# A change to a kernel

A Trainium2 kernel in Tile. Each change is traced through the code before it is run; then its result is given, and at the end why.

## The inputs

From the reference program:

~~~python
D_MODEL = 1024
BATCH = 1
SEQ = 256
DEPTH = 1
GRID_W = 64
CTX_LEN = 256
HEAD_DIM = 64
A_HEADS = 8
A_KV_HEADS = 2
A_GROUP = A_HEADS // A_KV_HEADS
A_WIDTH = A_HEADS * HEAD_DIM
B_HEADS = 4
B_V_DIM = 2 * HEAD_DIM
B_WIDTH = B_HEADS * B_V_DIM
N_BRANCH = 2
A_Q_COLS = A_HEADS * HEAD_DIM
A_KV_COLS = A_KV_HEADS * HEAD_DIM
B_QK_COLS = B_HEADS * 2 * HEAD_DIM
IN_SPLIT = [A_Q_COLS, A_KV_COLS, A_KV_COLS, B_QK_COLS, B_QK_COLS, B_WIDTH, D_MODEL, D_MODEL]
IN_COLS = sum(IN_SPLIT)
IN_OFFSETS = [int(v) for v in np.cumsum(IN_SPLIT)[:-1]]
ROPE_THETA = 10000.0
AXIS_PAIRS = HEAD_DIM // 4
Q_BLOCK = 128
N_EXPERTS = 32
TOP_K = 4
D_EXPERT = D_MODEL
SWIGLU_LIMIT = 7.0
SWIGLU_ALPHA = 1.702
MOE_BLOCK = 128
N_MOD = 6
EPS = 1e-6
SUBLN_EPS = 1e-5
N_HEADS_SB = 8
N_HEADS_FOX = 8
N_HEADS_MOBA = 8
BRANCH_WIDTH = 8 * HEAD_DIM
N_BRANCH_2 = 3
D_FF = 4 * D_MODEL
MOBA_BLOCK = 256
MOBA_TOPK = 3
MOBA_Q_CHUNK = 32
RMS_EPS = 1e-6
NEG_INF = -1e30
FORGET_BIAS_INIT = 2.0
def setup_inputs(seed=0):
    out = dict(first_inputs(seed))
    for name, value in second_inputs(seed + 1).items():
        if name != "x":
            out[name + "_2"] = value
    return out
def setup_inputs(seed=0):
    import zlib
    import numpy as np
    out = dict(_drawn_inputs(seed))
    spreads = {}
    factors = {'norm_attn': 4.557,
     'q_norm_a': 8.0,
     'k_norm_a': 8.0,
     'q_norm_b': 6.902,
     'k_norm_b': 7.443,
     'lambda_q1': 4.374,
     'lambda_q2': 181.104,
     'lambda_k2': 4.676,
     'subln_b': 3.871,
     'router_b': 3.994,
     'b_gate': 8.0,
     'b_up': 8.0,
     'b_down': 8.0,
     'norm_mix_2': 4.473,
     'norm_mlp_2': 9.299,
     'norm_final_2': 19.997}
    for name, (base, spread) in spreads.items():
        noise = np.random.default_rng([zlib.crc32(name.encode()), seed]).standard_normal(out[name].shape)
        drawn = base * np.exp(spread * noise) if base else spread * noise
        out[name] = __import__('jax').numpy.asarray(drawn.astype(out[name].dtype))
    for name, factor in factors.items():
        out[name] = (out[name] * factor).astype(out[name].dtype)
    return out
~~~

## The kernel

This version passes the check below. Parts that the changes do not touch are left out, as marked.

~~~python
from contextlib import ExitStack
import numpy as np
import concourse.bass as bass
import concourse.tile as tile
from concourse import mybir
F32 = mybir.dt.float32
F32R = mybir.dt.float32r
BF = mybir.dt.bfloat16
I32 = mybir.dt.int32
U32 = mybir.dt.uint32
AF = mybir.ActivationFunctionType
OP = mybir.AluOpType
AX = mybir.AxisListType
PSUM = bass.MemoryType.PSUM
D = 1024
T = 256
NE = 32
CAP = 64
NPAIR = NE // 2
# ... lines 20 to 40 left out
    after = (p[:, None] > p[None, :]).astype(np.float32)
# ... lines 42 to 64 left out
def build(tc, I, out, dbg=None, stop=None):
# ... lines 66 to 68 left out
    def pool(name, bufs=1, st=None, **kw):
# ... lines 70 to 77 left out
    def at(name):
# ... lines 79 to 82 left out
    whp = pool("whp", bufs=3)
# ... lines 84 to 87 left out
    sl = {k: I[k][0] for k in (
        "x", "ctx", "w_ada", "w_in", "w_oa", "w_ob", "w_out", "router_w", "w_gate", "w_up", "w_down",
        "b_gate", "b_up", "b_down", "w_in_2", "w_branch_2", "w_out_2", "w_up_2", "w_down_2")}
# ... lines 91 to 107 left out
    ada_src = [sl["w_ada"][:, 2048 * g:2048 * g + 2048].rearrange("(k p) n -> p k n", p=128) for g in range(3)]
# ... lines 109 to 114 left out
    def add_oab(key, c0):
        oa, ob = sl["w_oa"], sl["w_ob"]
# ... lines 117 to 124 left out
    def add_first(s):
        for kk in range(4):
            src = sl["w_ada"][256 * kk:256 * kk + 256, 0:2048].rearrange("(k p) (f h n) -> p k f h n", p=128, f=2, h=2)
# ... lines 128 to 133 left out
    qa_src = feat(sl["w_in"], 0, 512)
    add(("qa", 0), qa_src[:, 0:4])
    add(("kva", 0), feat(sl["w_in"], 512, 256))
    add_first(1)
    add(("qa", 1), qa_src[:, 4:8])
    add_cols("kb", sl["w_in"], 1280, (1, 1))
    add_cols("qb", sl["w_in"], 768, (1, 1))
    add_cols("vb", sl["w_in"], 1792, (1, 1))
    for c in range(4):
        add_cols(("g1", c), sl["w_in"], 2304 + 512 * c, ((1, 1), (2, 2), (2, 1), (1, 0))[c])
# ... lines 144 to 146 left out
    add_cols(("wo", 0), sl["w_out"], 0)
    add_cols(("wo", 1), sl["w_out"], 512)
    def add_exp(nm, p, h):
        for jh in range(2):
            for ab in range(2):
                add((nm, p, h, jh, ab), feat(sl["w_" + nm][2 * p + ab], 512 * h, 512)[:, 4 * jh:4 * jh + 4])
    for p in range(NPAIR + 1):
        if p < NPAIR:
# ... lines 155 to 159 left out
        if p < NPAIR:
            add_exp("gate", p, 1)
            add_exp("up", p, 1)
    for n, c0 in (("a", 0), ("b", 1536), ("c", 3080)):
        add_cols(("k2", n), sl["w_in_2"], c0 + 512)
        add_cols(("q2", n), sl["w_in_2"], c0)
        add_cols(("v2", n), sl["w_in_2"], c0 + 1024)
    for n in range(3):
        for h in range(2):
            add_cols(("g2", n, h), sl["w_in_2"], 4616 + 1024 * n + 512 * h)
        add_rows(("br", n), sl["w_branch_2"][n], 0)
    add_cols(("wo2", 0), sl["w_out_2"], 0)
    add_cols(("wo2", 1), sl["w_out_2"], 512)
    for c in range(9):
        if c < 8:
            add_cols(("fu", c), sl["w_up_2"], 512 * c)
        if c > 0:
            add_rows(("fd", c - 1), sl["w_down_2"], 512 * (c - 1))
    nxt = [0]
    live = {}
# ... lines 180 to 235 left out
            wl = whp.tile([128, 1024], F32, name="wl", tag="wl")
# ... lines 237 to 321 left out
    x_sb = keep.tile([128, 2, D], F32, name="x_sb")
# ... lines 323 to 326 left out
    gm_b = keep.tile([128, D], F32, name="gm_b")
# ... lines 328 to 332 left out
    b3 = {nm: keep.tile([96, D], BF, name=nm + "3") for nm in ("b_gate", "b_up")}
# ... lines 334 to 340 left out
    def part_rstd(parts, out=None):
        ss = small.tile([128, 2], F32, name="ss", tag="ss")
        V.tensor_tensor(ss, parts[:, :, 0], parts[:, :, 1], op=OP.add)
        return rsqrt(ss, 2, 1.0 / D, 1e-6, out)
# ... lines 345 to 356 left out
    def row_rstd(src):
# ... lines 358 to 361 left out
        return rsqrt(ss, 2, 1.0 / D, 1e-6)
# ... lines 363 to 386 left out
    def body():
# ... lines 388 to 397 left out
        nc.sync.dma_start(out=x_sb, in_=sl["x"].rearrange("(t p) d -> p t d", p=128))
# ... lines 399 to 406 left out
        nc.sync.dma_start(out=xc, in_=sl["ctx"].rearrange("(t p) d -> p t d", p=128))
# ... lines 408 to 507 left out
        ga_b = p1.tile([128, D], F32, name="ga_b")
# ... lines 509 to 678 left out
        def attend_b():
# ... lines 680 to 694 left out
            def trans(u):
# ... lines 696 to 700 left out
                at_ = pp.tile([128, 4, 128], F32, name="at", tag="pt")
# ... lines 702 to 791 left out
        at("proj")
# ... lines 793 to 809 left out
        nc.scalar.dma_start(out=rw, in_=sl["router_w"].rearrange("(j p) n -> p j n", p=128))
        nc.scalar.dma_start(out=rbr, in_=I["router_b"])
        for nm in ("b_gate", "b_up"):
            o = b3[nm]
            t = big("bt")
            u = t[:, 1024:].bitcast(BF)[:96, :D]
            t = t[:96, :D]
            for k in range(3):
                nc.sync.dma_start(out=t[32 * k:32 * k + 32], in_=sl[nm])
# ... lines 819 to 836 left out
        at("attn")
# ... lines 838 to 842 left out
        for h in range(2):
# ... lines 844 to 861 left out
            for b in range(2):
                j = 4 * h + 2 * b
                m1 = pp.tile([128, 2, T], F32, name="m1", tag="pexp")
                m2 = pp.tile([128, 2, T], F32, name="m2", tag="pexp1")
                V.scalar_tensor_tensor(out=m1, in0=tg[0][:, j:j + 2], scalar=1.0, in1=pso[b], op0=OP.add, op1=OP.mult)
                V.scalar_tensor_tensor(out=m2, in0=tg[1][:, j:j + 2], scalar=1.0, in1=psq[b], op0=OP.add, op1=OP.mult)
                V.tensor_tensor(m1, m1, m2, op=OP.add)
# ... lines 869 to 909 left out
        at("x1")
# ... lines 911 to 914 left out
        at("x2")
        block2()
    def moe(pl, parts):
        ph = phase()
        m1 = pool("m1", st=ph)
        m2 = pool("m2", bufs=2, st=ph)
# ... lines 921 to 933 left out
        eq = m2.tile([128, 2, 4, 32], F32, name="teq", tag="sc")
# ... lines 935 to 945 left out
        with nc.allow_low_precision(reason="at most one of the four is 1, the others are 0"):
# ... lines 947 to 952 left out
        V.scalar_tensor_tensor(out=pos, in0=pp_, scalar=1.0, in1=sel_b, op0=OP.add, op1=OP.mult)
        V.tensor_scalar(out=pos, in0=pos, scalar1=-1.0, scalar2=None, op0=OP.add)
        def token_weights():
            V.tensor_reduce(out=sm[:, :, 0], in_=pr, axis=AX.X, op=OP.add)
            V.reciprocal(sm[:, :, 1], sm[:, :, 0])
            V.tensor_tensor(pr, pr, sm[:, :, 1:2].to_broadcast([128, 2, 4]), op=OP.mult)
            V.tensor_tensor(eq, eq, pr.unsqueeze(3).to_broadcast([128, 2, 4, 32]), op=OP.mult)
            V.tensor_reduce(out=wt, in_=eq.rearrange("p t k e -> p t e k"), axis=AX.X, op=OP.add)
            dump("wt", wt)
            t = m1.tile([128, 2, 32], F32, name="w3t")
            V.tensor_copy(w3[:, :, 0], wt)
            V.tensor_tensor(t, wt, w3[:, :, 0], op=OP.subtract)
            V.tensor_copy(w3[:, :, 1], t)
            V.tensor_tensor(t, t, w3[:, :, 1], op=OP.subtract)
            V.tensor_copy(w3[:, :, 2], t)
        pairs = {}
        def prep1(p):
            gr = m2.tile([128, 2, 2, CAP], F32, name="gr", tag="gr")
            for tt in range(2):
                for e in range(2):
                    V.tensor_scalar(out=gr[:, tt, e], in0=iota, scalar1=pos[:, tt, 2 * p + e:2 * p + e + 1],
                                    scalar2=rr[:, tt:tt + 1], op0=OP.is_equal, op1=OP.mult)
            gb = m2.tile([128, 2, 2, CAP], BF, name="gb", tag="gb")
            V.tensor_tensor(gb, iota.unsqueeze(1).unsqueeze(1).to_broadcast([128, 2, 2, CAP]),
                            pos[:, :, 2 * p:2 * p + 2].unsqueeze(3).to_broadcast([128, 2, 2, CAP]), op=OP.is_equal)
            pairs[p] = dict(gr=gr, gb=gb)
        def prep2(p):
            d = pairs[p]
            xg = m2.tile([128, 8, 2 * CAP], F32, name="xg", tag="xg")
            n = 2 if p == 0 else 4
            for g in range(8 // n):
                ps = bank("a", shape=(128, n, 2 * CAP))
                for k in range(n):
                    j = n * g + k
                    for tt in range(2):
                        PE.matmul(ps[:, k], x_sb[:, tt, 128 * j:128 * j + 128],
                                  d["gr"][:, tt].rearrange("p e s -> p (e s)"), start=tt == 0, stop=tt == 1)
                for k in range(n):
                    j = n * g + k
                    if g % 2:
                        V.tensor_scalar(out=xg[:, j], in0=ps[:, k], scalar1=abm[:, 0, j:j + 1],
                                        scalar2=abm[:, 1, j:j + 1], op0=OP.mult, op1=OP.add)
                    else:
                        S.activation(xg[:, j], ps[:, k], AF.Identity, bias=abm[:, 1, j:j + 1],
                                     scale=abm[:, 0, j:j + 1])
            d["xg"] = xg
        def prep3(p):
            d = pairs[p]
            gb = d["gb"].rearrange("p t e s -> p t (e s)")
            ps = bank("a", dt=BF, shape=(128, T))
            for tt in range(2):
                PE.transpose(ps[:, 128 * tt:128 * tt + 128], gb[:, tt], identb)
            sc = m2.tile([128, T], F32, name="sc", tag="sc")
            V.tensor_copy(r32(sc), ps)
            pw = bank("a", shape=(128, 3, 32))
            for tt in range(2):
                PE.matmul(pw.rearrange("p a e -> p (a e)"), gb[:, tt], w3[:, tt].rearrange("p a e -> p (a e)"),
                          start=tt == 0, stop=tt == 1)
            ws = m2.tile([128, 1], F32, name="ws", tag="ws")
            for ab in range(2):
                V.tensor_reduce(out=ws[64 * ab:64 * ab + 64], in_=pw[64 * ab:64 * ab + 64, :, 2 * p + ab],
                                axis=AX.X, op=OP.add)
            d["sc"] = sc
            d["ws"] = ws
        ov = m1.tile([128, 96], F32, name="ov")
        oidx = m1.tile([128, 96], F32, name="oidx")
        nov = m1.tile([128, 1], I32, name="nov")
        def count_blocks():
            pc = bank("a", shape=(128, 32))
            for tt in range(2):
                PE.matmul(pc, ones_b, sel_b[:, tt], start=tt == 0, stop=tt == 1)
            V.tensor_tensor(ov.rearrange("p (k e) -> p k e", k=3), pc.unsqueeze(1).to_broadcast([128, 3, 32]),
                            ebase.rearrange("p (k e) -> p k e", k=3), op=OP.is_gt)
            V.tensor_tensor_scan(out=oidx, data0=ones[:, 0:96], data1=ov, initial=0.0, op0=OP.mult, op1=OP.add)
            V.tensor_copy(nov, oidx[:, 95:96])
            V.tensor_tensor(oidx, oidx, ov, op=OP.subtract)
        prep1(0)
        count_blocks()
        prep2(0)
        w3 = m1.tile([128, 2, 3, 32], BF, name="w3")
# ... lines 1033 to 1046 stand in the diff
                    PE.matmul(acc[tt][h], wtt[:, 128 * tt:128 * tt + 128], bd[:, 512 * h:512 * h + 512],
                              start=False, stop=False)
        for tt in range(2):
            for h in range(2):
                PE.matmul(acc[tt][h], kh[0:32, 384:512], kh[0:32], start=True, stop=False)
        tc.keep_in_program_order(S.preload_act_table_set("sigmoid_and_others"))
        state = {}
        def expert_mm(nm, p, h, lhs, bias):
            ps = bank("a")
            if bias is not None:
                PE.matmul(ps, sel3[:, 2 * p:2 * p + 2].rearrange("p e s -> p (e s)"),
                          b3[bias][:, 512 * h:512 * h + 512], start=True, stop=False)
            for jh in range(2):
                w = [live[(nm, p, h, jh, ab)].rearrange("p (j n) -> p j n", j=4) for ab in range(2)]
                for jj in range(4):
                    j = 4 * jh + jj
                    for ab in range(2):
                        PE.matmul(ps[64 * ab:64 * ab + 64], lhs(j, ab), w[ab][:, jj],
                                  start=bias is None and j == 0, stop=j == 7)
                for ab in range(2):
                    free((nm, p, h, jh, ab))
            return ps
        def xg_of(p):
            xg = pairs[p]["xg"]
            return lambda j, ab: xg[:, j, 64 * ab:64 * ab + 64]
        def gate(p, h):
            ps = expert_mm("gate", p, h, xg_of(p), "b_gate")
            gs = whp.tile([128, 1024], F32, name="gs", tag="wh")
            g_, s_ = gs[:, 0:512], gs[:, 512:1024]
            V.tensor_scalar(out=g_, in0=ps, scalar1=7.0, scalar2=None, op0=OP.min)
            S.activation(s_, g_, AF.Sigmoid, scale=1.702)
            V.tensor_tensor(g_, g_, s_, op=OP.mult)
            state["g", p, h] = g_
        def up(p, h):
            ps = expert_mm("up", p, h, xg_of(p), "b_up")
            u_ = m2.tile([128, 512], F32, name="e2", tag="e2")
            V.tensor_scalar(out=u_, in0=ps, scalar1=7.0, scalar2=-7.0, op0=OP.min, op1=OP.max)
            V.scalar_tensor_tensor(out=u_, in0=u_, scalar=1.0, in1=state.pop(("g", p, h)), op0=OP.add, op1=OP.mult)
            state["a", p, h] = u_
        def trans(p, h):
            a = state.pop(("a", p, h))
            if h == 0:
                state["at", p] = m2.tile([128, 8, 128], F32, name="at", tag="at")
            ps = bank("a", shape=(128, 4, 128))
            for i in range(4):
                PE.transpose(ps[:, i], a[:, 128 * i:128 * i + 128], ident)
            S.copy(state["at", p][:, 4 * h:4 * h + 4], ps)
        def down(p, h):
            at_ = state["at", p]
            ps = expert_mm("down", p, h, lambda j, ab: at_[:, j, 64 * ab:64 * ab + 64], None)
            ws = pairs[p]["ws"]
            y = whp.tile([128, 1024], F32, name="y", tag="wl")
            yh, yl = y[:, 0:512], y[:, 512:1024]
            split_out(yh, yl, ps, ws)
            state["y", p, h] = (yh, yl)
        def scatter(p):
            sc = pairs[p]["sc"]
            for h in range(2):
                yh, yl = state.pop(("y", p, h))
                for tt in range(2):
                    st_ = r32(sc[:, 128 * tt:128 * tt + 128])
                    PE.matmul(acc[tt][h], st_, r32(yh), start=False, stop=False)
                    PE.matmul(acc[tt][h], st_, r32(yl), start=False, stop=p == NPAIR - 1)
        it = m1.tile([128, 1], F32, name="it")
        G.memset(it, 0.0)
        def overflow():
            nv = nc.values_load(nov[0:1, 0:1], min_val=0, max_val=16)
            with tc.For_i(0, nv, 1):
                oh = m1.tile([128, 96], F32, name="oh")
                eb = m1.tile([128, 8], F32, name="eb")
                V.scalar_tensor_tensor(out=oh, in0=oidx, scalar=it, in1=ov, op0=OP.is_equal, op1=OP.mult)
                jk = m1.tile([128, 96], F32, name="jk")
                V.scalar_tensor_tensor(out=jk, in0=oh, scalar=1.0, in1=eid, op0=OP.mult, op1=OP.mult,
                                       accum_out=eb[:, 0:1])
                V.scalar_tensor_tensor(out=jk, in0=oh, scalar=1.0, in1=ebase, op0=OP.mult, op1=OP.mult,
                                       accum_out=eb[:, 1:2])
                V.tensor_scalar(out=it, in0=it, scalar1=1.0, scalar2=None, op0=OP.add)
                ei = m1.tile([1, 1], I32, name="ei")
                V.tensor_copy(ei, eb[0:1, 0:1])
                ev = nc.sync.value_load(ei[0:1, 0:1], min_val=0, max_val=NE - 1)
                one = m1.tile([128, 32], F32, name="one")
                V.tensor_scalar(out=one, in0=iota[:, :32], scalar1=eb[:, 0:1], scalar2=None, op0=OP.is_equal)
                jk2 = m1.tile([128, 32], F32, name="jk2")
                for tt in range(2):
                    V.scalar_tensor_tensor(out=jk2, in0=one, scalar=1.0, in1=pos[:, tt], op0=OP.mult, op1=OP.mult,
                                           accum_out=eb[:, 2 + tt:3 + tt])
                    V.scalar_tensor_tensor(out=jk2, in0=one, scalar=1.0, in1=wt[:, tt], op0=OP.mult, op1=OP.mult,
                                           accum_out=eb[:, 4 + tt:5 + tt])
                    V.tensor_scalar(out=eb[:, 2 + tt:3 + tt], in0=eb[:, 2 + tt:3 + tt], scalar1=eb[:, 1:2], scalar2=None,
                                    op0=OP.subtract)
                gr = m2.tile([128, 2, CAP], F32, name="gr", tag="gr")
                gw = m2.tile([128, 2, CAP], F32, name="gw", tag="gb")
                for tt in range(2):
                    V.tensor_scalar(out=gr[:, tt], in0=iota, scalar1=eb[:, 2 + tt:3 + tt],
                                    scalar2=rr[:, tt:tt + 1], op0=OP.is_equal, op1=OP.mult)
                    V.tensor_scalar(out=gw[:, tt], in0=iota, scalar1=eb[:, 2 + tt:3 + tt],
                                    scalar2=eb[:, 4 + tt:5 + tt], op0=OP.is_equal, op1=OP.mult)
                ps = bank("a", shape=(128, 8, CAP))
                for j in range(8):
                    for tt in range(2):
                        PE.matmul(ps[:, j], x_sb[:, tt, 128 * j:128 * j + 128], gr[:, tt], start=tt == 0, stop=tt == 1)
                xo = m2.tile([128, 8, CAP], F32, name="xo", tag="xg")
                V.tensor_tensor(xo, ps, abm[:, 0].unsqueeze(2).to_broadcast([128, 8, CAP]), op=OP.mult)
                V.tensor_tensor(xo, xo, abm[:, 1].unsqueeze(2).to_broadcast([128, 8, CAP]), op=OP.add)
                sw = m2.tile([64, T], F32, name="sw", tag="gr")
                ps = bank("a", shape=(64, T))
                for tt in range(2):
                    PE.transpose(ps[:, 128 * tt:128 * tt + 128], gw[:, tt], ident)
                V.tensor_copy(sw, ps)
                def block_mm(nm, lhs, h):
                    ps = bank("a", shape=(64, 512))
                    for q in range(4):
                        w = whp.tile([128, 1024], F32, name="wh", tag="wh").rearrange("p (k n) -> p k n", k=2)
                        src = sl["w_" + nm][bass.ds(ev, 1)].rearrange("o (j p) n -> p (o j) n", p=128)
                        nc.sync.dma_start(out=w, in_=src[:, 2 * q:2 * q + 2, 512 * h:512 * h + 512])
                        for k in range(2):
                            j = 2 * q + k
                            PE.matmul(ps, lhs(j), w[:, k], start=j == 0, stop=j == 7)
                    return ps
                def block_bias(nm, h):
                    t = whp.tile([64, 512], F32, name="bb", tag="wl")
                    nc.sync.dma_start(out=t, in_=sl[nm][bass.ds(ev, 1), 512 * h:512 * h + 512].to_broadcast([64, 512]))
                    return t
                ato = m2.tile([128, 8, CAP], F32, name="ato", tag="at")
                for h in range(2):
                    ps = block_mm("gate", lambda j: xo[:, j], h)
                    bt = block_bias("b_gate", h)
                    g_ = m2.tile([64, 512], F32, name="e2", tag="e2")
                    V.tensor_tensor(g_, ps, bt, op=OP.add)
                    V.tensor_scalar(out=g_, in0=g_, scalar1=7.0, scalar2=None, op0=OP.min)
                    s_ = whp.tile([64, 512], F32, name="s_", tag="wl")
                    S.activation(s_, g_, AF.Sigmoid, scale=1.702)
                    V.tensor_tensor(g_, g_, s_, op=OP.mult)
                    ps = block_mm("up", lambda j: xo[:, j], h)
                    bt = block_bias("b_up", h)
                    u_ = whp.tile([64, 512], F32, name="u_", tag="wl")
                    V.tensor_tensor(u_, ps, bt, op=OP.add)
                    V.tensor_scalar(out=u_, in0=u_, scalar1=7.0, scalar2=-7.0, op0=OP.min, op1=OP.max)
                    V.scalar_tensor_tensor(out=u_, in0=u_, scalar=1.0, in1=g_, op0=OP.add, op1=OP.mult)
                    ps = bank("a", shape=(128, 4, CAP))
                    for i in range(4):
                        PE.transpose(ps[:, i], u_[:, 128 * i:128 * i + 128], ident[:64, :64])
                    V.tensor_copy(ato[:, 4 * h:4 * h + 4], ps)
                for h in range(2):
                    s = slice(512 * h, 512 * h + 512)
                    ps = block_mm("down", lambda j: ato[:, j], h)
                    y_ = whp.tile([64, 512], F32, name="y_", tag="wl")
                    V.tensor_copy(y_, ps)
                    for tt in range(2):
                        PE.matmul(acc[tt][h], sw[:, 128 * tt:128 * tt + 128], y_, start=False, stop=False)
        overflow()
        for p in range(NPAIR + 1):
            if p == NPAIR:
                set_room(5)
            if p < NPAIR:
                gate(p, 0)
            if p > 0:
                trans(p - 1, 1)
            if p < NPAIR:
# ... lines 1206 to 1212 stand in the diff
            if p < NPAIR:
                trans(p, 0)
                if p + 1 < NPAIR:
                    prep1(p + 1)
                gate(p, 1)
            if p > 0:
                scatter(p - 1)
            if p < NPAIR:
                if p + 1 < NPAIR:
                    prep2(p + 1)
                up(p, 1)
                if p + 1 < NPAIR:
                    prep3(p + 1)
        for h in range(2):
            for tt in range(2):
                s = slice(512 * h, 512 * h + 512)
                t = m2.tile([128, 512], F32, name="e2", tag="e2")
                V.tensor_tensor(t, acc[tt][h], gm_b[:, s], op=OP.mult)
                V.tensor_tensor(x_sb[:, tt, s], x_sb[:, tt, s], t, op=OP.add)
        ph.close()
    def block2():
        ph = phase()
        q1 = pool("q1", st=ph)
        q2 = pool("q2", bufs=2, st=ph)
        q3 = pool("q3", bufs=3, st=ph)
        limit[0] = len(quarters)
        hi_t = q1.tile([128, 8, T], F32, name="hi_t")
        lo_t = q1.tile([128, 8, T], F32, name="lo_t")
        after = q1.tile([128, 128], F32, name="after")
        nc.scalar.dma_start(out=after, in_=I["k_after"])
        km = q1.tile([128, 2816], BF, name="km")
        nc.scalar.dma_start(out=km, in_=I["k_mix"])
        mask_b, rel_b = km[:, 0:384], km[:, 384:768]
        slope_b = km[:, 768:1792].rearrange("p (h n) -> p h n", h=8)
        pick_b = km[:, 1792:2816].rearrange("p (h n) -> p h n", h=8)
        fw = q1.tile([128, 8, 8], F32, name="fw")
        nc.scalar.dma_start(out=fw, in_=feat(sl["w_in_2"], 3072, 8))
        bf_ = q1.tile([8, 1], F32, name="bf_")
        nc.scalar.dma_start(out=bf_, in_=I["b_forget_2"].rearrange("o e -> e o"))
        pre = tc.keep_in_program_order(S.preload_act_table_set("natural_log_exp_and_others"))
        last_ln = [None]
        for g in range(4):
            feat_split(g, cols[:, 32:40], hi_t, lo_t)
        parts = new_parts()
        for h in range(2):
            for tt in range(2):
                part_sq(parts, tt, h, x_sb[:, tt, 512 * h:512 * h + 512])
        r2 = q1.tile([128, 2], F32, name="r2")
        part_rstd(parts, r2)
        rbc = q1.tile([128, T], F32, name="rbc")
        def spread():
            rd = q1.tile([128, 2, 128], F32, name="rd")
            V.tensor_copy(rd, r2.unsqueeze(2).to_broadcast([128, 2, 128]))
            ps = bank("b", shape=(128, T))
            for tt in range(2):
                PE.matmul(ps[:, 128 * tt:128 * tt + 128], rd[:, tt], ident, start=tt == 0, stop=tt == 1)
            S.copy(rbc, ps)
        bg.extend([lambda: None, lambda: None, spread])
        rbc2 = rbc.unsqueeze(1).to_broadcast([128, 2, T])
        dump("h2", hi_t)
        tiles2 = [(lambda j, s=slice(128 * tt, 128 * tt + 128): hi_t[:, j, s],
                   lambda j, s=slice(128 * tt, 128 * tt + 128): lo_t[:, j, s]) for tt in range(2)]
        kqv = {}
        def project(n):
            kv = big("kv")
            kt = kv[:, :1024].rearrange("p (i t) -> p i t", i=4)
            vt = kv[:, 1024:].rearrange("p (a n) -> p a n", a=2)
            qt = q2.tile([128, 4, T], F32, name="qt", tag="qt")
            ps = [bank("a", shape=(128, 2, T)) for _ in range(2)]
            dense_feat(("k2", n), hi_t, lo_t, ps)
            for b in range(2):
                V.tensor_tensor(kt[:, 2 * b:2 * b + 2], ps[b], rbc2, op=OP.mult)
            ps = [bank("a", shape=(128, 2, T)) for _ in range(2)]
            dense_feat(("q2", n), hi_t, lo_t, ps)
            for b in range(2):
                V.scalar_tensor_tensor(out=qt[:, 2 * b:2 * b + 2], in0=ps[b], scalar=0.125, in1=rbc2,
                                       op0=OP.mult, op1=OP.mult)
            ps = [bank("a") for _ in range(2)]
            dense_tok(("v2", n), tiles2, ps, 512)
            for tt in range(2):
# ... lines 1293 to 1481 left out
        at("o2")
# ... lines 1483 to 1499 left out
        at("x3")
# ... lines 1501 to 1530 left out
        nf = big("nf")[:, :D]
        nc.scalar.dma_start(out=nf, in_=I["norm_final_2"].unsqueeze(0).to_broadcast([128, D]))
# ... lines 1533 to 1557 left out
_INS = ['x', 'c', 'ctx', 'c_ctx', 'w_ada', 'b_ada', 'norm_attn', 'w_in', 'q_norm_a', 'k_norm_a', 'q_norm_b',
        'k_norm_b', 'lambda_q1', 'lambda_k1', 'lambda_q2', 'lambda_k2', 'subln_b', 'w_oa', 'w_ob', 'w_out',
        'norm_mlp', 'router_w', 'router_b', 'w_gate', 'b_gate', 'w_up', 'b_up', 'w_down', 'b_down',
        'norm_mix_2', 'w_in_2', 'b_forget_2', 'w_branch_2', 'w_out_2', 'norm_mlp_2', 'w_up_2', 'w_down_2',
        'norm_final_2']
def kernel(**inputs):
# ... lines 1564 to 1571 left out
    out = nc.dram_tensor("out_0_dram", (1, T, D), F32, kind="ExternalOutput").ap()
# ... lines 1573 to 1576 left out
~~~

## The check

Each version is built for the chip and then run in the instruction-level simulator with its race detector on. The run must end, and the outputs must be finite and agree with the reference within bounds. A version can fail by a data race, a semaphore race, a deadlock, NaN or inf, wrong values, a read of memory that it has not written, or a refusal by the build. The simulator fills memory that was never written with NaN and refuses most reads of bytes that still belong to an earlier tile. Tile gives a tile its slot at its first write; tiles of one tag take their slots in the order in which the code first writes them, while other ready work may be reordered; a deadlock over slots is found when the kernel is built. The race detector takes semaphore waits and drains, with what follows from them, as order. Queue order serves between TensorE's matmuls and transposes, except in the row-tile case below; on another engine it does not order a compute instruction's write after an earlier compute instruction's read, whatever the distance. It also counts as data races, when nothing orders them, two engines on one PSUM bank and 32-partition quadrant, reads included; two matmuls from different row tiles of one tiling mode into one bank and quadrant; and two Pool instructions in which different Q7 cores both read or both write the same 16 partitions, the cores being counted from each operand's start partition. A wait on an engine's compute instruction covers its earlier compute instructions. Most reads of SBUF or PSUM bytes last written under another tensor's name are refused, padding included.

## Change 1, to the kernel above

~~~diff
--- before.py
+++ after.py
@@ -1033,14 +1033,14 @@
         token_weights()
         sel3 = m1.tile([96, NE, CAP], BF, name="sel3")
         nc.scalar.dma_start(out=sel3, in_=I["k_sel"].rearrange("p (e s) -> p e s", e=NE))
-        bd = m2.tile([32, D], F32, name="bd", tag="at")
-        nc.scalar.dma_start(out=bd, in_=sl["b_down"])
         acc = [[bank("b") for _ in range(2)] for _ in range(2)]
-        def start_sums():
+        def down_bias():
+            bd = m2.tile([32, D], F32, name="bd", tag="xg")
+            nc.scalar.dma_start(out=bd, in_=sl["b_down"])
             pt = bank("a", shape=(32, T))
             for tt in range(2):
                 PE.transpose(pt[:, 128 * tt:128 * tt + 128], wt[:, tt], ident)
-            wtt = m2.tile([32, T], F32, name="wtt", tag="e2")
+            wtt = m2.tile([32, T], F32, name="wtt", tag="gr")
             V.tensor_copy(wtt, pt)
             for tt in range(2):
                 for h in range(2):
@@ -1206,7 +1206,8 @@
                 up(p, 0)
             if p == 0:
                 prep3(0)
-                start_sums()
+            if p == NPAIR - 1:
+                down_bias()
             if p > 0:
                 down(p - 1, 0)
                 down(p - 1, 1)
~~~

### Trace

1. The diff, in order.
 - Removed: `bd = m2.tile([32, D], F32, ... tag="at")` and its scalar-queue load, which stood before the `acc` allocation.
 - Renamed: `start_sums` becomes `down_bias`. It now allocates `bd` itself under tag "xg" and loads it.
 - `wtt` moves from tag "e2" to tag "gr".
 - The call moves from p == 0, after `prep3(0)`, to p == 15, after `up(15, 0)` and before `down(14, 0)`. It uses one "a" bank (`pt`) and the four `acc` banks.

2. Sizes. An xg tile is [128, 8, 128] F32, 4096 bytes per partition; `bd` is 1024 × 4 = 4096. A gr tile is 2·2·64·4 = 1024; `wtt` is 256·4 = 1024. "at" (8·128·4) and "e2" (512·4) keep their largest members. No slot grows.

3. Tag "xg", two slots. Does `bd` land on an xg that is still read? First writes run xg0 from `prep2(0)`, `xo` inside the overflow loop, xg1 at p=0, xg2 at p=1, and so on, with xg14 at p=13 and xg15 at p=14. At p=15 `prep2` is guarded by `p + 1 < NPAIR`, so `bd` is the next and last. It needs the slot of xg14, whose last readers are the matmuls of `up(14, 1)`, written at the end of trip 14. xg15, still wanted by `gate(15, 1)` and `up(15, 1)`, holds the other slot. The load waits only on work written before it, so no cycle arises on the scalar queue.

4. Tag "gr", two slots. The order is gr0, the overflow's `gr` and `sw`, gr1, …, gr14 (p=13), gr15 (p=14), `wtt`. The slot of gr14 is free after the matmuls of `prep2(14)` at p=13. gr15 was read by `prep2(15)` in trip 14. The copy `V.tensor_copy(wtt, pt)` waits on earlier PE work, through Tile's own release. No later gr exists.

5. The tags left behind. "at" now runs `ato`, at0, at1, …; "e2" loses one early tile. Each remaining tile still has its write before its reads. Fewer tiles in a rotation add no wait.

6. Who writes the new reads? `bd[:, 512h:512h+512]` covers 32 partitions and all 1024 columns, written whole by the DMA under the name `bd`. `wtt` is written whole, [32, 256], from `pt`, whose two halves come from the two transposes. `wt` comes from `token_weights()`, and no printed line writes it afterwards. Its allocation is in lines left out, so a shared tag cannot be examined; the printed uses treat it as a standing tile that the overflow also reads.

7. Is the accumulator still opened before everything that adds to it? The `kh` matmuls with `start=True` stand at `moe` level, outside the function, since their `for tt` is indented like `def`. They run before `overflow()` and the loop. They cover all 128 partitions and 512 columns of each bank, setting the written bits. The Trainium skill's PSUM page says a later matmul without `first_mm` adds where the bit is set. So `scatter(0)` at p=1 adds correctly without the bias having come first.

8. Is the bias added once and inside the group? Trips: p=0 makes no call now; p=7 makes none; p=15 makes one; p=16 makes none, as NPAIR is 16. `scatter(14)` runs later in trip 15, and `scatter(15)` at p=16 carries `stop=True`. Only then do the final `V.tensor_tensor(t, acc[tt][h], ...)` reads occur. The bias uses `start=False`, so it clears nothing; the sum is the same up to fp32 rounding order.

9. Row tiles. The bias has K=32 from partition 0; scatter has K=128. Could the new neighbours `scatter(13)`, bias, `scatter(14)` be two row tiles of one mode? The 32-row matmuls into `acc` (kh and bias) all sit at row 0, the overflow's `sw` has K=64 from row 0, and scatter is the full array: no two differ in row tile within one mode. The TensorE page states that matmuls start and complete in program order, so the sums land in order.

10. Bank "a". At the call, the ps of `up(15, 0)` has its one reader, the clamp to `u_`, already written. `pt` is read by one VectorE copy before the banks of `down(14, ·)` are asked for. No "a" tile is held across the call. Legality: the transposes are F32 into an F32 bank, VectorE reads PSUM and writes SBUF, and both matmul operands are F32 in SBUF starting at partition 0.

11. Weight stream. `down_bias` touches neither `live` nor `free`, so the quarter order is untouched.

12. No fault was found. The riskiest access is the `bd` load into the slot of xg14; it closes by `if p + 1 < NPAIR` around `prep2`, which leaves xg15 in the other slot and no later xg to collide. The remaining doubt is the unseen allocation of `wt`. The forecast is a pass.

Verdict before the run: it passes the check (chance of passing: 92 in 100).

### Result

The version passed the check.

## Why change 1 passed

A near version deadlocked:

~~~text
DeadlockException: Deadlock detected!
Tile wtt_6954 (needed by I-6955, InstTensorCopy from kernel.py::1044) is waiting for a slot of tag 'sc' of pool 'm2' (bufs=2); all of that tag's slots are held by sc_6636, sc_6876.
Tile y_7133 (needed by I-7134, InstActivation from kernel.py::385) is waiting for a slot of tag 'wl' of pool 'whp' (bufs=3); all of that tag's slots are held by y_6985, y_7013, y_7113.
If the tiles on a line above must be live at the same time, raise bufs= for their tag or give some of them another tag.
  line 1574, in kernel: with _tile.TileContext(nc) as tc:
~~~

From that version to this one:

~~~diff
--- before.py
+++ after.py
@@ -1041,5 +1041,5 @@
             for tt in range(2):
                 PE.transpose(pt[:, 128 * tt:128 * tt + 128], wt[:, tt], ident)
-            wtt = m2.tile([32, T], F32, name="wtt", tag="sc")
+            wtt = m2.tile([32, T], F32, name="wtt", tag="gr")
             V.tensor_copy(wtt, pt)
             for tt in range(2):
~~~

The easiest break was the slot for `wtt`, because `down_bias` runs at p == 15 before `scatter(14)`. With tag "sc" the two holders are, likely, the tiles of pairs 14 and 15, written by `prep3` in trips 13 and 14. The first is last read by `scatter(14)`, written after the call. That scatter adds into the same `acc` banks after the bias matmuls, and those need `wtt`. So `wtt` waits for `scatter(14)` and `scatter(14)` waits for `wtt`. The message shows the first wait, and a consequence of the second: `wtt_6954` waits on `sc_6636, sc_6876`. `y_7133`, likely `down(15, 1)`, waits on three y tiles; two are likely pair 14's, last read by `scatter(14)`.

Tag "gr" breaks the cycle. Pair 14's `gr` is last read by `prep2(14)` in trip 13 and pair 15's by `prep2(15)` in trip 14; `if p + 1 < NPAIR` stops any later one. `bd` is likewise safe in the older "xg" slot, last read by `up(14, 1)`.

The sum stays right because the `kh` matmuls open each bank with `start=True` beforehand. The deciding rule, from the code and the message, is that a tile may wait only for a slot whose last reader does not depend on it.

The trace in hindsight. The forecast was right. Step 4 decided it: the "gr" slot given to `wtt` was last read by `prep2(14)` in trip 13, before the call. Step 3 did the same for `bd` and xg14, and steps 7 and 8 closed the late bias against `start=True` and `stop=p == NPAIR - 1`. Step 12 ranked `bd` as riskiest, while the near version shows the deadlock on `wtt`. Step 6 rested on the left-out allocation of `wt`, and step 7 on the left-out `kh`; in this simulator run the pass settles that `wt` still held good data at p == 15 and that the sums agree. A run on the chip: not run.

To carry over. When a block moves later in a software-pipelined loop and borrows another tag's slot, list the tiles that hold that tag's slots at the new place and check that at least one of them has no remaining reader that depends on the block's own result.
